# A change to a kernel

A Trainium2 kernel in raw Bass for eight cores. Each change is traced through the code before it is run; then its result is given, and at the end why.

## The reference

~~~python
import math
import jax, jax.numpy as jnp
from jax import lax
import numpy as np
D_MODEL = 2048
BATCH = 4
SEQ = 4096
DEPTH = 1
CHUNK = 64
Q_BLOCK = 128
EPS = 1e-6
NEG_INF = -1e30
ROPE_THETA = 10000.0
MLA_HEADS = 8
Q_LORA = 512
KV_LORA = 256
QK_NOPE = 128
QK_ROPE = 64
V_HEAD = 128
MLA_WIDTH = MLA_HEADS * V_HEAD
FOX_HEADS = 8
FOX_HEAD_DIM = 128
FOX_WIDTH = FOX_HEADS * FOX_HEAD_DIM
MIX_WIDTH = MLA_WIDTH + FOX_WIDTH
IN_SPLITS = (Q_LORA, KV_LORA, QK_ROPE, FOX_WIDTH, FOX_WIDTH, FOX_WIDTH, FOX_HEADS)
IN_DIM = sum(IN_SPLITS)
FFN_HIDDEN = ((8 * D_MODEL // 3 + 255) // 256) * 256
kernel_name = "hybrid_mla_fox_parallel_heads"
def rms_norm(x, g):
    xf = x.astype(jnp.float32)
    y = xf * lax.rsqrt(jnp.mean(xf * xf, axis=-1, keepdims=True) + EPS)
    return y.astype(x.dtype) * g
def apply_rope(x, cos, sin):
    half = x.shape[-1] // 2
    x1, x2 = x[..., :half], x[..., half:]
    return jnp.concatenate([x1 * cos - x2 * sin, x2 * cos + x1 * sin], axis=-1)
def block_attention(q, k, v, scale, causal_unit, log_decay=None):
    B, H, S, _ = q.shape
    dv = v.shape[-1]
    n_blocks = S // Q_BLOCK
    key_unit = jnp.arange(S) // causal_unit
    def one_block(i):
        start = i * Q_BLOCK
        q_i = lax.dynamic_slice_in_dim(q, start, Q_BLOCK, axis=2)
        t = start + jnp.arange(Q_BLOCK)
        s = jnp.einsum('bhqd,bhkd->bhqk', q_i, k).astype(jnp.float32) * scale
        if log_decay is not None:
            c_i = lax.dynamic_slice_in_dim(log_decay, start, Q_BLOCK, axis=2)
            s = s + c_i[..., :, None] - log_decay[..., None, :]
        allowed = key_unit[None, :] <= (t // causal_unit)[:, None]
        s = jnp.where(allowed, s, NEG_INF)
        p = jax.nn.softmax(s, axis=-1).astype(v.dtype)
        return jnp.einsum('bhqk,bhkd->bhqd', p, v)
    out = lax.map(one_block, jnp.arange(n_blocks))
    return out.transpose(1, 2, 0, 3, 4).reshape(B, H, S, dv)
def setup_inputs(seed: int = 0) -> dict:
    key = jax.random.key(seed)
    ks = jax.random.split(key, 20)
    def nrm(k, shape, fan_in):
        return jax.random.normal(k, shape, jnp.float32) * fan_in ** -0.5
    def gain(k, shape):
        return 1.0 + 0.02 * jax.random.normal(k, shape, jnp.float32)
    x = jax.random.normal(ks[0], (BATCH, SEQ, D_MODEL), jnp.float32)
    offset = jax.random.randint(ks[1], (BATCH,), 0, 4096, dtype=jnp.int32)
    positions = (jnp.arange(SEQ, dtype=jnp.int32)[None, :] + offset[:, None]).astype(jnp.int32)
    return {
        "x": x,
        "positions": positions,
        "g_attn_norm": gain(ks[2], (DEPTH, D_MODEL)),
        "w_in": nrm(ks[3], (DEPTH, D_MODEL, IN_DIM), D_MODEL),
        "b_forget": jax.random.uniform(ks[4], (DEPTH, FOX_HEADS), jnp.float32, 1.0, 4.0),
        "g_q_lat": gain(ks[5], (DEPTH, Q_LORA)),
        "w_uq": nrm(ks[6], (DEPTH, Q_LORA, MLA_HEADS * (QK_NOPE + QK_ROPE)), Q_LORA),
        "g_kv_lat": gain(ks[7], (DEPTH, KV_LORA)),
        "w_ukv": nrm(ks[8], (DEPTH, KV_LORA, MLA_HEADS * (QK_NOPE + V_HEAD)), KV_LORA),
        "g_out_mla": gain(ks[9], (DEPTH, MLA_WIDTH)),
        "g_out_fox": gain(ks[10], (DEPTH, FOX_WIDTH)),
        "w_out": nrm(ks[11], (DEPTH, MIX_WIDTH, D_MODEL), MIX_WIDTH),
        "g_ffn_norm": gain(ks[12], (DEPTH, D_MODEL)),
        "w_gate": nrm(ks[13], (DEPTH, D_MODEL, FFN_HIDDEN), D_MODEL),
        "w_up": nrm(ks[14], (DEPTH, D_MODEL, FFN_HIDDEN), D_MODEL),
        "w_down": nrm(ks[15], (DEPTH, FFN_HIDDEN, D_MODEL), FFN_HIDDEN),
        "g_final_norm": gain(ks[16], (D_MODEL,)),
    }
def reference(x, positions, g_attn_norm, w_in, b_forget, g_q_lat, w_uq, g_kv_lat,
              w_ukv, g_out_mla, g_out_fox, w_out, g_ffn_norm, w_gate, w_up, w_down,
              g_final_norm):
    B, S, _ = x.shape
    inv_freq = ROPE_THETA ** (-jnp.arange(0, QK_ROPE, 2, dtype=jnp.float32) / QK_ROPE)
    ang = positions.astype(jnp.float32)[..., None] * inv_freq
    cos = jnp.cos(ang)[:, :, None, :].astype(x.dtype)
    sin = jnp.sin(ang)[:, :, None, :].astype(x.dtype)
    split_idx = list(np.cumsum(IN_SPLITS)[:-1])
    for l in range(DEPTH):
        h = rms_norm(x, g_attn_norm[l])
        proj = h @ w_in[l]
        q_lat, kv_lat, k_rope, fq, fk, fv, f_logit = jnp.split(proj, split_idx, axis=-1)
        q = (rms_norm(q_lat, g_q_lat[l]) @ w_uq[l]).reshape(B, S, MLA_HEADS, QK_NOPE + QK_ROPE)
        q_nope, q_pe = q[..., :QK_NOPE], q[..., QK_NOPE:]
        q_pe = apply_rope(q_pe, cos, sin)
        kv = (rms_norm(kv_lat, g_kv_lat[l]) @ w_ukv[l]).reshape(B, S, MLA_HEADS, QK_NOPE + V_HEAD)
        k_nope, v_mla = kv[..., :QK_NOPE], kv[..., QK_NOPE:]
        k_pe = apply_rope(k_rope[:, :, None, :], cos, sin)
        k_pe = jnp.broadcast_to(k_pe, (B, S, MLA_HEADS, QK_ROPE))
        q_mla = jnp.concatenate([q_nope, q_pe], axis=-1).transpose(0, 2, 1, 3)
        k_mla = jnp.concatenate([k_nope, k_pe], axis=-1).transpose(0, 2, 1, 3)
        v_mla = v_mla.transpose(0, 2, 1, 3)
        o_mla = block_attention(q_mla, k_mla, v_mla, 1.0 / math.sqrt(QK_NOPE + QK_ROPE), CHUNK)
        o_mla = o_mla.transpose(0, 2, 1, 3).reshape(B, S, MLA_WIDTH)
        q_fox = fq.reshape(B, S, FOX_HEADS, FOX_HEAD_DIM).transpose(0, 2, 1, 3)
        k_fox = fk.reshape(B, S, FOX_HEADS, FOX_HEAD_DIM).transpose(0, 2, 1, 3)
        v_fox = fv.reshape(B, S, FOX_HEADS, FOX_HEAD_DIM).transpose(0, 2, 1, 3)
        log_f = jax.nn.log_sigmoid(f_logit.astype(jnp.float32) + b_forget[l].astype(jnp.float32))
        c = jnp.cumsum(log_f.transpose(0, 2, 1), axis=-1)
        o_fox = block_attention(q_fox, k_fox, v_fox, 1.0 / math.sqrt(FOX_HEAD_DIM), 1, c)
        o_fox = o_fox.transpose(0, 2, 1, 3).reshape(B, S, FOX_WIDTH)
        mixed = jnp.concatenate([rms_norm(o_mla, g_out_mla[l]), rms_norm(o_fox, g_out_fox[l])], axis=-1)
        x = x + mixed @ w_out[l]
        h2 = rms_norm(x, g_ffn_norm[l])
        x = x + (jax.nn.silu(h2 @ w_gate[l]) * (h2 @ w_up[l])) @ w_down[l]
    return rms_norm(x, g_final_norm)
~~~

## The kernel

This version passes the check below. Parts that the changes do not touch are left out, as marked.

~~~python
import contextlib
import math
import numpy as np
import concourse.bass as bass
import concourse.mybir as mybir
from concourse.bass_utils import run_bass_kernel_spmd
F32 = mybir.dt.float32
BF16 = mybir.dt.bfloat16
I32 = mybir.dt.int32
U8 = mybir.dt.uint8
AF = mybir.ActivationFunctionType
ALU = mybir.AluOpType
AX = mybir.AxisListType
D = 2048
S = 4096
NB = 32
NO = 16
FF = 5632
NCH = FF // 128
# ... lines 20 to 24 left out
ARENA_BYTES = 211968
# ... lines 26 to 37 left out
class Prog:
# ... lines 39 to 45 left out
    def op(self, eng, fn, reads=(), writes=(), dma_sem=None):
# ... lines 47 to 70 left out
        for b in reads:
            rl = self.state[b][1]
            if dma_sem is None:
                for i_ in range(len(rl)):
                    if rl[i_].eng == eng and rl[i_].dma_sem is None:
# ... lines 76 to 87 left out
    def emit(self):
        nc = self.nc
        sem_names = set()
        for e in ENGS:
            for o in self.ops[e]:
                if o.dma_sem is not None:
                    sem_names.add("d_" + o.dma_sem)
        sem_names = sorted(sem_names)
        all_names = ["e_" + e for e in ENGS] + sem_names
        with contextlib.ExitStack() as st:
            sems = {n: st.enter_context(nc.semaphore(n)) for n in all_names}
            cnt = {n: 0 for n in all_names}
            for e in ENGS:
                for o in self.ops[e]:
                    if o.dma_sem is not None:
                        n = "d_" + o.dma_sem
# ... lines 104 to 138 left out
class Arena:
    def __init__(self, P, arena_ap):
        self.P = P
# ... lines 142 to 147 left out
        self.cap = ARENA_BYTES
    def alloc(self, name, shape, dt, parts=128):
        self.uid += 1
        name = "%s#%d" % (name, self.uid)
        n = 1
        for s in shape:
            n *= s
        size = (n * _DTSZ[dt] + 63) // 64 * 64
        off = self.top
        self.top += size
        self.peak = max(self.peak, self.top)
        assert self.top <= self.cap, ("SBUF arena overflow", name, self.top)
        inh = []
        for (nm, o, s) in self.dead:
            if o < off + size and off < o + s:
                inh.extend(self.P.touch.get(nm, {}).values())
        self.P.inherit[name] = inh
        self.live.append((name, off, size))
        v = self.a[0:parts, off:off + n * _DTSZ[dt]].bitcast(dt)
        if len(shape) == 2:
            v = v.rearrange("p (a b) -> p a b", a=shape[0])
        elif len(shape) == 3:
            v = v.rearrange("p (a b c) -> p a b c", a=shape[0], b=shape[1])
        return name, v
    def at(self, name, shape, dt, off):
        self.uid += 1
        name = "%s#%d" % (name, self.uid)
        n = 1
        for s in shape:
            n *= s
        size = n * _DTSZ[dt]
        assert off % 64 == 0 and off + size <= ARENA_BYTES, (name, off, size)
        inh = []
        for (nm, o, s) in self.dead + self.live:
            if o < off + size and off < o + s:
                inh.extend(self.P.touch.get(nm, {}).values())
        self.P.inherit[name] = inh
        self.dead.append((name, off, size))
        v = self.a[:, off:off + size].bitcast(dt)
        if len(shape) == 2:
            v = v.rearrange("p (a b) -> p a b", a=shape[0])
        elif len(shape) == 3:
            v = v.rearrange("p (a b c) -> p a b c", a=shape[0], b=shape[1])
        return name, v
    def mark(self):
        return (self.top, len(self.live))
    def release(self, mark):
        top, nl = mark
        self.dead.extend(self.live[nl:])
        del self.live[nl:]
        self.top = top
def build_program():
    nc = bass.Bass("TRN2", target_bir_lowering=False)
    def din(name, shape, dt=F32):
        return nc.dram_tensor(name, list(shape), dt, kind="ExternalInput").ap()
    xT = din("xT", [8, 128, 16, 512])
    x_own = din("x_own", [S // 2, D])
# ... lines 205 to 214 left out
    w_out = din("w_out", [D, D])
    w_gate = din("w_gate", [D, FF])
    w_up = din("w_up", [D, FF])
    w_down = din("w_down", [FF, D])
# ... lines 219 to 223 left out
    g_fin = din("g_fin", [D])
# ... lines 225 to 229 left out
    dlt_d = din("c_dlt", [128, 2 * NO])
    maskM_d = din("c_maskM", [128, 512])
    maskF_d = din("c_maskF", [128, 512])
    out_d = nc.dram_tensor("out", [S // 2, D], F32, kind="ExternalOutput").ap()
    def scratch(name, shape, dt=BF16):
        return nc.dram_tensor(name, list(shape), dt, kind="Internal").ap()
    KTM = scratch("s_ktm", [8, 128, S])
    KTF = scratch("s_ktf", [8, 128, S])
    VM = scratch("s_vm", [S, 1024])
    VF = scratch("s_vf", [S, 1024])
    QTN = scratch("s_qtn", [8, 128, S // 2])
    QTP = scratch("s_qtp", [8, 64, S // 2])
    QTF = scratch("s_qtf", [8, 128, S // 2])
    OTS = scratch("s_ots", [16, 128, S // 2])
    KPE = scratch("s_kpe", [64, S])
    ROPE = scratch("s_rope", [3, 32, S], F32)
# ... lines 246 to 251 stand in the diff
        banks = [ps_all[:, i * 512:(i + 1) * 512] for i in range(8)]
        P = Prog(nc)
        A = Arena(P, arena_t[:])
        BK = [("ps", i) for i in range(8)]
        def bf_bank(i):
            return banks[i][:].bitcast(BF16).rearrange("p (a b) -> p a b", a=8)
        def dma(q, out, in_, reads, writes, sem):
            return P.op(q, lambda e: e.dma_start(out=out, in_=in_), reads=reads, writes=writes, dma_sem=sem)
        def mm(out, lhsT, rhs, start, stop, reads, writes):
            return P.op("pe", lambda e: e.matmul(out, lhsT=lhsT, rhs=rhs, start=start, stop=stop), reads=reads, writes=writes)
        def tr(out, in_, reads, writes):
            return P.op("pe", lambda e: e.transpose(out=out, in_=in_, identity=identb), reads=list(reads) + [k_identb], writes=writes)
        def act(out, in_, func, reads, writes, bias=None, scale=None, accum=None):
            kw = {}
            if bias is not None:
                kw["bias"] = bias
            if scale is not None:
                kw["scale"] = scale
            if accum is not None:
                kw["accum_out"] = accum
            return P.op("act", lambda e: e.activation(out=out, in_=in_, func=func, **kw), reads=reads, writes=writes)
        def amul(out, in_, c, reads, writes):
            return P.op("act", lambda e: e.mul(out=out, in_=in_, mul=c), reads=reads, writes=writes)
        def tcopy(eng, out, in_, reads, writes):
            if eng == "act":
                return P.op("act", lambda e: e.copy(out=out, in_=in_), reads=reads, writes=writes)
            return P.op(eng, lambda e: e.tensor_copy(out=out, in_=in_), reads=reads, writes=writes)
        def tt(eng, out, in0, in1, op, reads, writes):
            return P.op(eng, lambda e: e.tensor_tensor(out=out, in0=in0, in1=in1, op=op), reads=reads, writes=writes)
# ... lines 281 to 284 left out
        def stt(eng, out, in0, scalar, in1, op0, op1, reads, writes):
            return P.op(eng, lambda e: e.scalar_tensor_tensor(out=out, in0=in0, scalar=scalar, in1=in1, op0=op0, op1=op1), reads=reads, writes=writes)
        def memset(eng, ap, val, writes):
            return P.op(eng, lambda e: e.memset(ap, val), writes=writes)
# ... lines 289 to 294 left out
        k_epsb, epsb = A.alloc("epsb", [1], F32)
        k_oneb, oneb = A.alloc("oneb", [1], F32)
        k_hpib, hpib = A.alloc("hpib", [1], F32)
        k_rsa, rstd_att = A.alloc("rstd_att", [NO * 2], F32)
# ... lines 299 to 305 left out
        def rsqrt_mean(ssq_ap, k_ssq, n_feat, out_ap, k_out, width):
            o = cnt_sm[0] % 2
            cnt_sm[0] += 1
            lnv = lnv_all[:, o * 32:o * 32 + width]
            act(lnv, ssq_ap, AF.Ln, [k_ssq, k_epsb], [(k_lnv, o)], bias=epsb, scale=1.0 / n_feat)
            act(out_ap, lnv, AF.Exp, [(k_lnv, o)], [k_out], scale=-0.5)
# ... lines 312 to 360 left out
        k_wkl, wkl = A.alloc("wkl", [16, 384], BF16)
        off_kl = A.live[-1][1]
        k_wvf, wvf = A.alloc("wvf", [16, 1032], BF16)
        k_wql, wql = A.alloc("wql", [16, 512], BF16)
        off_ql = A.live[-1][1]
        k_wfq, wfq = A.alloc("wfq", [8, 16, 128], BF16)
        off_fq = A.live[-1][1]
        k_wfk, wfk = A.alloc("wfk", [8, 16, 128], BF16)
        off_fk = A.live[-1][1]
        k_hT, hT = A.alloc("hT", [2, 16, 512], BF16)
        off_h1 = A.live[-1][1] + 16384
        k_xs, xs = A.alloc("xs", [2, 4, 512], F32)
        off_xs = A.live[-1][1]
        k_sq, sq = A.alloc("sq", [2, 4, 512], BF16)
        off_sq = A.live[-1][1]
# ... lines 376 to 559 left out
        q0 = [lambda: st0.__setitem__("ql", u_ql(0)), lambda: u_Q(0, 0), lambda: u_qln(0, st0["ql"])]
        q0 += [lambda h=h: u_Q(0, h) for h in range(1, 8)]
        weave(q0, prep_units(2))
# ... lines 563 to 565 left out
        for f in lu[:6]:
            f()
        o_ = off_kl
        k_wkn, wkn = A.at("wkn", [2, 1024], BF16, o_)
        k_wkv, wkv = A.at("wkv", [2, 1024], BF16, o_ + 4096)
        k_wuqn, wuqn = A.at("wuqn", [4, 1024], BF16, o_ + 8192)
# ... lines 572 to 590 stand in the diff
        k_negc, negc = A.at("negc", [NB, 8], F32, o_ + 4608)
        k_maskF, maskF = A.at("maskF", [2, 2, 128], BF16, o_ + 5632)
        k_maskM, maskM = A.at("maskM", [2, 2, 128], F32, o_ + 7680)
        k_osb, osb = A.at("osb", [2, 4, 129], F32, o_ + 9728)
        k_rcb, rcb = A.at("rcb", [2, 4], F32, o_ + 13888)
        k_of, of32 = A.at("of32", [512], F32, o_ + 14336)
        o_ = off_xs
        k_trif, trif = A.at("trif", [128], F32, o_)
        k_onesf, onesf = A.at("onesf", [128], F32, o_ + 512)
        k_z, z = A.at("z", [NB, 8], F32, o_ + 1024)
        k_l, lpos = A.at("lpos", [NB, 8], F32, o_ + 2048)
        k_tb, tbc = A.at("tbc", [NB, 8], F32, o_ + 3072)
        k_pre, pre = A.at("pre", [NB, 8], F32, o_ + 4096)
        k_ps, psum_ = A.at("pairs", [NO, 8], F32, o_ + 5120)
# ... lines 605 to 613 stand in the diff
        dma("sp", maskM, maskM_d.rearrange("p (a b c) -> p a b c", a=2, b=2), [], [k_maskM], "c3")
        flog_keys = [(k_flog, n) for n in range(NB)]
        tt("dve", z, flog, bfg.unsqueeze(1).broadcast_to([128, NB, 8]), ALU.add, flog_keys + [k_bfg], [k_z])
        ts("dve", z, z, -80.0, None, ALU.max, None, [k_z], [k_z])
        act(lpos, z, AF.Exp, [k_z], [k_l], scale=-1.0)
        act(lpos, lpos, AF.Ln, [k_l, k_oneb], [k_l], bias=oneb, scale=1.0)
# ... lines 620 to 625 left out
        def c_chain1():
            lflat = lpos.rearrange("p n h -> p (n h)")
            bt, bo = nbank(), nbank()
            mm(banks[bt][:, 0:256], trif, lflat, True, True, [k_trif, k_l], [BK[bt]])
            mm(banks[bo][:, 0:256], onesf, lflat, True, True, [k_onesf, k_l], [BK[bo]])
            tcopy("dve", tbc.rearrange("p n h -> p (n h)"), banks[bo][:, 0:256], [BK[bo]], [k_tb])
# ... lines 632 to 642 left out
            for g in range(4):
                tt("dve", biasg[:, g], negc, Sx[:, 4 * g:4 * g + 1, :].broadcast_to([128, NB, 8]), ALU.subtract, [k_negc] + sxk, [(k_bg, g)])
                tt("dve", rel[:, :, 4 * g:4 * g + 4], Sx[:, 4 * g:4 * g + 1, :].broadcast_to([128, 4, 8]).rearrange("p i h -> p h i"),
                   negc[:, 8 * g:8 * g + 4, :].rearrange("p i h -> p h i"), ALU.subtract, [k_negc] + sxk, [(k_rel, g)])
            act(wrel.rearrange("p a h -> p h a"), rel, AF.Exp, [(k_rel, g) for g in range(4)], [k_wr])
        def c_chain2():
            b = nbank()
            P.op("pe", lambda e: e.transpose(out=banks[b][:, 0:128], in_=rel.rearrange("p h a -> p (h a)"), identity=identf),
                 reads=[(k_rel, g) for g in range(4)] + [k_identf], writes=[BK[b]])
            tcopy("dve", relT, banks[b][:, 0:128], [BK[b]], [k_relT])
            dma("sp", CB, relT, [k_relT], ["CB"], "cb")
# ... lines 654 to 657 left out
            f()
        c_chain2()
        o_ = off_fk
        k_cb, cb = A.at("cb", [2, S // 2], F32, o_)
        k_Q1, QT1 = A.at("QT1", [S // 2], BF16, o_ + 16384)
# ... lines 663 to 674 stand in the diff
        dma("sp", gout, g_out.partition_broadcast(128), [], [k_gout], "c12")
        memset("dve", kpeT[64:128, :], 0.0, [(k_kpeT, "z")])
        for sl in range(2):
            memset("dve", QP[64:128, sl, :], 0.0, [(k_QP, sl, "z")])
        VM_v = VM.rearrange("(n p) c -> p n c", p=128)
        VF_v = VF.rearrange("(n p) c -> p n c", p=128)
        HORD = list(range(8, 16)) + list(range(8))
        def head_loads(q, hi):
            if hi >= 16:
                return
            hh = HORD[hi]
            fox = hh >= 8
            h = hh % 8
            sl = hi % 2
            sx = q[0]
            kq, QT = QTs[sl]
# ... lines 691 to 700 stand in the diff
            else:
                dma(q, QP[0:64, sl, :], QTP[h], [("QTP", h // 2, g) for g in range(4)], [(k_QP, sl)], "QP%d%s" % (sl, sx))
        head_loads("pool", 0)
        head_loads("pool", 1)
        dma("pool", kpeT[0:64, :], KPE, [("KPE", t) for t in range(NT)], [k_kpeT], "kpe")
# ... lines 706 to 721 left out
        def m_qp(g, c, half):
# ... lines 723 to 726 left out
            dst, kd = ((qa, k_qa), (qb, k_qb))[half]
# ... lines 728 to 771 left out
        for hi, hh in enumerate(HORD):
            for g in (3, 2, 1, 0):
                ul = [(m, 0) for m in range(4 * g)] + [(4 * g + i, i) for i in range(4)]
                lst_ = []
                for (m, i) in ul:
                    dia = m >= 4 * g
# ... lines 778 to 786 left out
        for u in units:
# ... lines 788 to 791 left out
            u["pslot"] = slot_ % 8
# ... lines 793 to 795 left out
        def pks(u):
            return [(k_PT, u["pslot"] + j) for j in range(len(u["tys"]))]
        def t_qk(u):
            sl = u["hi"] % 2
            fox = u["hh"] >= 8
            kq, QT = QTs[sl]
            W = 512 - 128 * u["i"]
            q0 = u["g"] * 512 + 128 * u["i"]
# ... lines 804 to 810 stand in the diff
                    mm(banks[b][:, 0:W], kpeT[:, n * 128:(n + 1) * 128], QP[:, sl, q0:q0 + W], False, True,
                       [k_kpeT, (k_kpeT, "z"), (k_QP, sl), (k_QP, sl, "z")], [BK[b]])
        def t_sm(u):
            fox = u["hh"] >= 8
            h = u["hh"] % 8
            sl = u["hi"] % 2
            W = 512 - 128 * u["i"]
            q0 = u["g"] * 512 + 128 * u["i"]
            nt = len(u["tys"])
            s, p = u["slot"], u["pslot"]
            par = u["i"] % 2
            if fox:
                ty = u["tys"][0]
                n = blk_n(u["m"], ty)
                if u["dia"]:
                    tt("dve", banks[s][:, 0:W], banks[s][:, 0:W], cb[:, sl, q0:q0 + W], ALU.add, [BK[s], (k_cb, sl)], [BK[s]])
                act(PT[:, p, 0:W], banks[s][:, 0:W], AF.Exp, [BK[s], (k_bg, u["g"])], [(k_PT, p)], bias=biasg[:, u["g"], n, h:h + 1], scale=1.0)
            else:
                sv = ps_all[:, s * 512:(s + 2) * 512].rearrange("p (o q) -> p o q", o=2)
                if u["dia"]:
                    tt("dve", sv[:, :, 0:128], sv[:, :, 0:128], maskM[:, par], ALU.add, bks(u) + [k_maskM], bks(u))
                act(PT[:, p:p + 2, 0:W], sv[:, :, 0:W], AF.Exp, bks(u), pks(u))
# ... lines 833 to 835 left out
        def t_pv(u, step):
            hi, hh, g, i = u["hi"], u["hh"], u["g"], u["i"]
            sl = hi % 2
            fox = hh >= 8
            gs = gcount[0] % 2
            two = fox and g > 0
            if two and u["fdia"]:
                for j in range(2):
                    a = 4 * g + 2 * j
                    tt("dve", osb[:, gs, 2 * j:2 * j + 2, :], banks[4 + j][:, 0:258].rearrange("p (q d) -> p q d", q=2),
                       wrel[:, a:a + 2, hh - 8:hh - 7].broadcast_to([128, 2, 129]), ALU.mult, [BK[4 + j], k_wr], [(k_osb, gs, j)])
            for j, ty in enumerate(u["tys"]):
# ... lines 848 to 856 stand in the diff
            for j in range(2):
                bv = banks[4 + j][:, 0:258].rearrange("p (q d) -> p q d", q=2)
                if two:
                    tt("dve", osb[:, gs, 2 * j:2 * j + 2, :], bv, osb[:, gs, 2 * j:2 * j + 2, :], ALU.add, [BK[4 + j], (k_osb, gs, j)], [(k_osb, gs, j)])
                else:
                    tcopy("dve", osb[:, gs, 2 * j:2 * j + 2, :], bv, [BK[4 + j]], [(k_osb, gs, j)])
            ok = [(k_osb, gs, 0), (k_osb, gs, 1)]
            of3 = of32.rearrange("p (q d) -> p q d", q=4)
            os3 = osq.rearrange("p (q d) -> p q d", q=4)
            P.op("dve", lambda e, o=rcb[:, gs].unsqueeze(2), i_=osb[:, gs, :, 128:129]: e.reciprocal(out=o, in_=i_), reads=ok, writes=[(k_rcb, gs)])
            tt("dve", of3, osb[:, gs, :, 0:128], rcb[:, gs].unsqueeze(2).broadcast_to([128, 4, 128]), ALU.mult, ok + [(k_rcb, gs)], [k_of])
            tt("dve", obf[:, gs], of3, gout[:, hh * 128:(hh + 1) * 128].unsqueeze(1).broadcast_to([128, 4, 128]), ALU.mult, [k_of, k_gout], [(k_obf, gs)])
            tt("dve", osq, of32, of32, ALU.mult, [k_of], [k_sq2])
            P.op("dve", lambda e, o=ssq_att[:, 4 * g:4 * g + 4, hh]: e.tensor_reduce(out=o, in_=os3, axis=AX.X, op=ALU.add),
                 reads=[k_sq2], writes=[(k_ssa, g, hh)])
            def do_tr():
                b = fbank()
                bv = bf_bank(b)
# ... lines 875 to 885 stand in the diff
            for ty in u["tys"]:
                c += (W / 2.4 + 3) * (1 if u["hh"] >= 8 else 2) + (W // 128) * 57
            return c
# ... lines 889 to 894 stand in the diff
        nfox = sum(1 for u in units if u["hh"] >= 8)
        for step in range(U + 8):
            if step < U:
                t_qk(units[step])
                t_sm(units[step])
            if step == nfox:
                todo = range(nfox - 4, nfox)
            else:
                todo = [step - (4 if step < nfox else 2)]
            for v in todo:
                if 0 <= v < U and (step <= nfox or v >= nfox):
                    t_pv(units[v], step)
            while events and events[0][0] <= step:
                events.pop(0)[1]()
            if step < nfox:
                credit += act_cost(units[step]) - pe_cost(units[step])
                while fi < len(filler) and filler[fi][0] <= credit:
                    credit -= filler[fi][0]
                    filler[fi][1]()
                    fi += 1
            if step == nfox - 9:
# ... lines 916 to 1044 stand in the diff
    for j in range(8):
        r += [4 * j, 4 * j + 3] if par == 0 else [4 * j + 1, 4 * j + 2]
    return r
def key_order(par):
    ow, ot = own_blocks(par), own_blocks(1 - par)
    r = []
    for g in range(4):
        r += ow[4 * g:4 * g + 4] + ot[4 * g:4 * g + 4]
    return r
def _consts(par):
    ob, tb = own_blocks(par), own_blocks(1 - par)
# ... lines 1056 to 1058 left out
    dlt = np.zeros((2, NO), np.float32)
    for a in range(NO):
        dlt[0, a] = float(tb[a] < ob[a])
# ... lines 1062 to 1131 left out
~~~

## The check

Each version is built for the chip and then run in the instruction-level simulator with its race detector on. The run must end, and the outputs must be finite and agree with the reference within bounds. A version can fail by a data race, a semaphore race, a deadlock, NaN or inf, wrong values, a read of memory that it has not written, or a refusal by the build. The simulator fills memory that was never written with NaN and refuses most reads of bytes that still belong to an earlier tile.

## Change 1, to the kernel above

~~~diff
--- before.py
+++ after.py
@@ -246,6 +246,8 @@
     CB = scratch("s_cb", [128, 128], F32)
     KVN = scratch("s_kvn", [8, 128, 2, 512])
     QNT = scratch("s_qnt", [4, 128, 4, 512])
+    X1S = scratch("s_x1", [NO, 128, D], F32)
+    H2S = scratch("s_h2", [8, 128, 16, 128])
     with contextlib.ExitStack() as es:
         arena_t = es.enter_context(nc.sbuf_tensor("arena", [128, ARENA_BYTES], U8))
         ps_all = es.enter_context(nc.psum_tensor("bank", [128, 4096], F32))[:]
@@ -572,19 +574,25 @@
         k_wuqp, wuqp = A.at("wuqp", [4, 1024], BF16, o_ + 16384)
         k_kvn, kvn = A.at("kvn", [8, 2, 512], BF16, o_ + 24576)
         k_qnt, qnt = A.at("qnt", [4, 4, 512], BF16, o_ + 40960)
-        k_KT, KT = A.at("KT", [2, S], BF16, o_ + 57344)
-        k_V, V = A.at("V", [2, NB, 130], BF16, o_ + 73728)
-        k_Q0, QT0 = A.at("QT0", [S // 2], BF16, o_ + 90368)
+        kKT, KTb, kV, Vb = [], [], [], []
+        for sl in range(2):
+            k_, t_ = A.at("KT%d" % sl, [S], BF16, o_ + 57344 + sl * 20608)
+            kKT.append(k_)
+            KTb.append(t_)
+            k_, t_ = A.at("V%d" % sl, [NB, 130], BF16, o_ + 65536 + sl * 20608)
+            kV.append(k_)
+            Vb.append(t_)
+        k_Q0, QT0 = A.at("QT0", [S // 2], BF16, o_ + 73856)
         dma("pool", wkn, w_kn, [], [k_wkn], "wkn")
         dma("pool", wkv, w_kv, [], [k_wkv], "wkv")
         dma("pool", wuqn, w_uqn, [], [k_wuqn], "wuqn")
         dma("pool", wuqp, w_uqp, [], [k_wuqp], "wuqp")
         for t in range(NT):
-            dma("pool", kvn[:, t], KVN[t], [("KVN", t)], [(k_kvn, t)], "kvn%d" % t)
+            dma("pool", kvn[:, t], KVN[t], [("KVN", t)], [(k_kvn, t)], "wfq%d" % t)
         for g in range(4):
             dma("pool", qnt[:, g], QNT[g], [("QNT", g)], [(k_qnt, g)], "qnt%d" % g)
         for sl in range(2):
-            memset("dve", V[:, sl, :, 128:130], 1.0, [(k_V, sl, "ones")])
+            memset("dve", Vb[sl][:, :, 128:130], 1.0, [(kV[sl], "ones")])
         o_ = off_h1
         k_bg, biasg = A.at("biasg", [4, NB, 8], F32, o_)
         k_wr, wrel = A.at("wrel", [NO, 8], F32, o_ + 4096)
@@ -605,9 +613,6 @@
         k_Sx, Sx = A.at("Sx", [NO, 8], F32, o_ + 5632)
         k_rel, rel = A.at("rel", [8, NO], F32, o_ + 6144)
         k_relT, relT = A.at("relT", [128], F32, o_ + 6656)
-        k_sq2, osq = A.at("osq", [512], F32, o_ + 7168)
-        k_cq, cq = A.at("cq", [2, 512], F32, o_ + 9216)
-        k_obf, obf = A.at("obf", [2, 4, 128], BF16, o_ + 13312)
         dma("sp", trif, tri_d, [], [k_trif], "c2")
         dma("sp", onesf, ones_d, [], [k_onesf], "c2")
         dma("pool", maskF, maskF_d.rearrange("p (a b c) -> p a b c", a=2, b=2), [], [k_maskF], "c4")
@@ -663,12 +668,15 @@
         k_QP, QP = A.at("QP", [2, S // 2], BF16, o_ + 20480)
         k_gout, gout = A.at("gout", [D], F32, o_ + 28672)
         k_PT, PT = A.at("PT", [8, 512], BF16, o_ + 36864)
-        k_stg, stg = A.at("stg", [4, 512], BF16, o_ + 45056)
+        k_sq2, osq = A.at("osq", [512], F32, o_ + 45056)
+        k_obf, obf = A.at("obf", [2, 4, 128], BF16, o_ + 47104)
         o_ = off_sq
         k_OTh, OTh = A.at("OTh", [2, S // 2], BF16, o_)
-        k_vs2, vs2 = A.at("vs2", [2, 1024], BF16, o_ + 8192)
-        k_qa, qa = A.at("qa", [512], F32, o_ + 12288)
-        k_qb, qb = A.at("qb", [512], F32, o_ + 14336)
+        k_stg, stg = A.at("stg", [4, 512], BF16, off_xs)
+        k_vs2, vs2 = A.at("vs2", [2, 1024], BF16, off_xs + 4096)
+        k_cq, cq = A.at("cq", [2, 512], F32, off_xs + 8192)
+        k_qa, qa = A.at("qa", [512], F32, off_xs + 12288)
+        k_qb, qb = A.at("qb", [512], F32, off_xs + 14336)
         k_ssa, ssq_att = A.at("ssq_att", [NO, 16], F32, o_ + 16384)
         k_kpeT, kpeT = A.at("kpeT", [S], BF16, o_ + 17408)
         QTs = ((k_Q0, QT0), (k_Q1, QT1))
@@ -691,10 +699,10 @@
             KTsrc, Vsrc, Qsrc = (KTF, VF_v, QTF) if fox else (KTM, VM_v, QTN)
             ktag, vtag, qtag = ("KTF", "VF", "QTF") if fox else ("KTM", "VM", "QTN")
             for i in range(4):
-                dma(q, KT[:, sl, i * 1024:(i + 1) * 1024], KTsrc[h][:, i * 1024:(i + 1) * 1024],
-                    [(ktag, h, 2 * i), (ktag, h, 2 * i + 1)], [(k_KT, sl, i)], "KT%d_%d%s" % (sl, i, sx))
-                dma(q, V[:, sl, i * 8:(i + 1) * 8, 0:128], Vsrc[:, i * 8:(i + 1) * 8, h * 128:(h + 1) * 128],
-                    [(vtag, n) for n in range(i * 8, (i + 1) * 8)], [(k_V, sl, i)], "V%d_%d%s" % (sl, i, sx))
+                dma(q, KTb[sl][:, i * 1024:(i + 1) * 1024], KTsrc[h][:, i * 1024:(i + 1) * 1024],
+                    [(ktag, h, 2 * i), (ktag, h, 2 * i + 1)], [(kKT[sl], i)], "KT%d_%d%s" % (sl, i, sx))
+                dma(q, Vb[sl][:, i * 8:(i + 1) * 8, 0:128], Vsrc[:, i * 8:(i + 1) * 8, h * 128:(h + 1) * 128],
+                    [(vtag, n) for n in range(i * 8, (i + 1) * 8)], [(kV[sl], i)], "V%d_%d%s" % (sl, i, sx))
             dma(q, QT, Qsrc[h], [(qtag, h, g) for g in range(4)], [kq], "QT%d%s" % (sl, sx))
             if fox:
                 dma(q, cb[:, sl], CB[h * 16:(h + 1) * 16].rearrange("a t -> (a t)").partition_broadcast(128), ["CB"], [(k_cb, sl)], "cbl%d%s" % (sl, sx))
@@ -804,7 +812,7 @@
             for j, ty in enumerate(u["tys"]):
                 n = blk_n(u["m"], ty)
                 b = u["slot"] + j
-                mm(banks[b][:, 0:W], KT[:, sl, n * 128:(n + 1) * 128], QT[:, q0:q0 + W], True, fox and not u["dia"], [(k_KT, sl, n // 8), kq], [BK[b]])
+                mm(banks[b][:, 0:W], KTb[sl][:, n * 128:(n + 1) * 128], QT[:, q0:q0 + W], True, fox and not u["dia"], [(kKT[sl], n // 8), kq], [BK[b]])
                 if fox and u["dia"]:
                     mm(banks[b][:, 0:128], identb, maskF[:, u["i"] % 2, ty], False, True, [k_identb, k_maskF], [BK[b]])
                 if not fox:
@@ -848,9 +856,9 @@
                 n = blk_n(u["m"], ty)
                 for q in range(i, 4):
                     b = obank(q)
-                    mm(banks[b][:, (q % 2) * 129:(q % 2) * 129 + 129], PT[:, u["pslot"] + j, (q - i) * 128:(q - i + 1) * 128], V[:, sl, n, 0:129],
+                    mm(banks[b][:, (q % 2) * 129:(q % 2) * 129 + 129], PT[:, u["pslot"] + j, (q - i) * 128:(q - i + 1) * 128], Vb[sl][:, n, 0:129],
                        (u["first"] or two and u["fdia"]) and j == 0 and q % 2 == 0, j == len(u["tys"]) - 1 and q in u["stops"],
-                       [(k_PT, u["pslot"] + j), (k_V, sl, n // 8), (k_V, sl, "ones")], [BK[b]])
+                       [(k_PT, u["pslot"] + j), (kV[sl], n // 8), (kV[sl], "ones")], [BK[b]])
             if not u["last"]:
                 return
             gcount[0] += 1
@@ -875,11 +883,10 @@
                 for q in range(4):
                     tr(bv[:, q, :], obf[:, gs, q], [(k_obf, gs)], [BK[b]])
                 tcopy("dve", OTh[:, sl, g * 512:(g + 1) * 512], bv[:, 0:4, :].rearrange("p a b -> p (a b)"), [BK[b]], [(k_OTh, sl, g)])
-                if g == 0:
-                    dma("sp", OTS[hh], OTh[:, sl], [(k_OTh, sl, g_) for g_ in range(4)], [("OTS", hh)], "OTh%d" % sl)
+                dma("sp", OTS[hh][:, g * 512:(g + 1) * 512], OTh[:, sl, g * 512:(g + 1) * 512], [(k_OTh, sl, g)], [("OTS", hh, g)], "OTh%d_%d" % (sl, g))
             events.append((step + (6 if fox else 4), do_tr))
             if g == 0:
-                head_loads("sp", hi + 2)
+                head_loads("pool", hi + 2)
         def pe_cost(u):
             W = 512 - 128 * u["i"]
             c = 0
@@ -889,6 +896,39 @@
         def act_cost(u):
             W = 512 - 128 * u["i"]
             return 240 + 0.833 * W * len(u["tys"])
+        w_out_v = w_out.rearrange("(c p) n -> p c n", p=128)
+        OTS_v = OTS.rearrange("c d t -> d c t")
+        k_wo, wo = [], []
+        GORD = (3, 2, 1, 0)
+        k_OTg, OTg = [], []
+        k_xr, xr = [], []
+        k_gffn, gffn = None, None
+        def pre_wo():
+            for ct in range(4):
+                k_, t_ = A.at("wo%d" % ct, [16, 512], BF16, off_kl + ct * 16384 if ct < 3 else off_fk)
+                k_wo.append(k_)
+                wo.append(t_)
+                for q in range(4):
+                    dma("pool", t_[:, q * 4:(q + 1) * 4, :], w_out_v[:, q * 4:(q + 1) * 4, ct * 512:(ct + 1) * 512], [], [(k_, q)], ("wkl%d" % q, "wvf%d" % q, "wfk%d" % q, "wfk%d" % (4 + q))[ct])
+            for r in range(3):
+                k_, t_ = A.at("xr%d" % r, [D], F32, (off_xs, off_xs + 8192, off_sq + 8192)[r])
+                k_xr.append(k_)
+                xr.append(t_)
+                x_load(r)
+        def x_load(bi):
+            a = GORD[bi // 4] * 4 + bi % 4
+            r = bi % 3
+            dma("sp", xr[r], x_own[a * 128:(a + 1) * 128, :], [], [(k_xr[r], ct) for ct in range(4)], "xr%d" % r)
+        def ot_load(gi):
+            g = GORD[gi]
+            sl = gi % 2
+            if gi < 2:
+                k_, t_ = A.at("OTg%d" % sl, [16, 512], BF16, off_kl + 57344 + sl * 20608)
+                k_OTg.append(k_)
+                OTg.append(t_)
+            for i in range(2):
+                dma("pool", OTg[sl][:, i * 8:(i + 1) * 8, :], OTS_v[:, i * 8:(i + 1) * 8, g * 512:(g + 1) * 512],
+                    [("OTS", c, g) for c in range(i * 8, (i + 1) * 8)], [(k_OTg[sl], i)], "OTg%d_%d" % (sl, i))
         gcount = [0]
         fi, credit = 0, 0.0
         U = len(units)
@@ -916,129 +956,163 @@
                 while fi < len(filler):
                     filler[fi][1]()
                     fi += 1
+            if step == nfox + 20:
+                pre_wo()
+            if step == U - 16:
+                ot_load(0)
         while events:
             events.pop(0)[1]()
+        ot_load(1)
         A.release(p1_mark)
         A.release(attn_mark)
-        A.cap = ARENA_BYTES
-        k_ssum, ssum = A.alloc("ssum", [NO * 2], F32)
-        ssa_keys = [(k_ssa, g, hh) for g in range(4) for hh in range(16)]
-        P.op("dve", lambda e: e.tensor_reduce(out=ssum, in_=ssq_att.rearrange("p a (g h) -> p (a g) h", g=2), axis=AX.X, op=ALU.add),
-             reads=ssa_keys, writes=[k_ssum])
-        rsqrt_mean(ssum, k_ssum, 1024, rstd_att, k_rsa, NO * 2)
-        k_gffn, gffn = A.alloc("gffn", [D], F32)
-        k_gfin, gfin = A.alloc("gfin", [D], F32)
+        k_ssum, ssum = A.alloc("ssum", [4, 8], F32)
+        k_ss2, ss2 = A.alloc("ss2", [NO], F32)
+        k_rs2, rs2 = A.alloc("rs2", [NO], F32)
+        k_ss3, ss3 = A.alloc("ss3", [NO], F32)
+        k_rs3, rs3 = A.alloc("rs3", [NO], F32)
+        k_gffn, gffn = A.at("gffn", [D], F32, off_kl + 49152)
         dma("sp", gffn, g_ffn.partition_broadcast(128), [], [k_gffn], "c13")
-        dma("sp", gfin, g_fin.partition_broadcast(128), [], [k_gfin], "c14")
-        k_x1, x1 = A.alloc("x1", [8, D], F32)
-        k_h2T, h2T = A.alloc("h2T", [16, 1024], BF16)
-        k_ss2, ss2 = A.alloc("ss2", [8], F32)
-        k_rs2, rs2 = A.alloc("rs2", [8], F32)
-        k_ss3, ss3 = A.alloc("ss3", [8], F32)
-        k_rs3, rs3 = A.alloc("rs3", [8], F32)
-        OTS_v = OTS.rearrange("c d t -> d c t")
-        w_out_v = w_out.rearrange("(c p) n -> p c n", p=128)
+        k_h2T, h2T = A.at("h2T", [16, 1024], BF16, off_fk + 16384)
+        k_hn2, hn2 = A.at("hn2", [2, D], BF16, off_sq + 17408)
+        k_h2s, h2s = A.at("h2s", [2, 16, 128], BF16, off_sq)
+        k_w, wgu = [], []
+        for o in (off_h1, off_h1 + 4096, off_h1 + 8192, off_h1 + 12288, off_kl + 73856, off_sq + 25600):
+            k_, t_ = A.at("wgu", [16, 128], BF16, o)
+            k_w.append(k_)
+            wgu.append(t_)
         w_gate_v = w_gate.rearrange("(k p) n -> p k n", p=128)
         w_up_v = w_up.rearrange("(k p) n -> p k n", p=128)
+        NG = NCH // 4
+        def gu_load(c):
+            for j, wv in enumerate((w_gate_v, w_up_v)):
+                sl = 2 * (c % 3) + j
+                cc = c % NCH
+                dma("pool", wgu[sl], wv[:, :, cc * 128:(cc + 1) * 128], [], [k_w[sl]], "wgu%d" % sl)
+        uc = [0]
+        def out_mm(bi):
+            gi, i = bi // 4, bi % 4
+            a = GORD[gi] * 4 + i
+            g = GORD[gi]
+            ot, kot = OTg[gi % 2], k_OTg[gi % 2]
+            r = bi % 3
+            for ct in range(4):
+                bm, bf_ = ((0, 1), (2, 3), (4, 5))[uc[0] % 3]
+                uc[0] += 1
+                for c in range(16):
+                    b = bm if c < 8 else bf_
+                    mm(banks[b], ot[:, c, i * 128:(i + 1) * 128], wo[ct][:, c, :], c % 8 == 0, c % 8 == 7, [(kot, c // 8), (k_wo[ct], c // 4)], [BK[b]])
+                xs_ = xr[r][:, ct * 512:(ct + 1) * 512]
+                stt("dve", xs_, banks[bm], rstd_att[:, 2 * a:2 * a + 1], xs_, ALU.mult, ALU.add, [BK[bm], (k_rsa, g), (k_xr[r], ct)], [(k_xr[r], ct)])
+                stt("dve", xs_, banks[bf_], rstd_att[:, 2 * a + 1:2 * a + 2], xs_, ALU.mult, ALU.add, [BK[bf_], (k_rsa, g), (k_xr[r], ct)], [(k_xr[r], ct)])
+        def norm2(bi):
+            r, s_ = bi % 3, bi % 2
+            xk = [(k_xr[r], ct) for ct in range(4)]
+            dma("sp", X1S[bi], xr[r], xk, [("X1S", bi)], "x1s%d" % r)
+            act(hn2[:, s_], xr[r], AF.Square, xk, [(k_hn2, s_), (k_ss2, bi)], accum=ss2[:, bi:bi + 1])
+            rsqrt_mean(ss2[:, bi:bi + 1], (k_ss2, bi), D, rs2[:, bi:bi + 1], (k_rs2, bi), 1)
+            stt("dve", hn2[:, s_], xr[r], rs2[:, bi:bi + 1], gffn, ALU.mult, ALU.mult, xk + [(k_rs2, bi), k_gffn, (k_hn2, s_)], [(k_hn2, s_)])
+            if bi + 3 < NO:
+                x_load(bi + 3)
+        def norm2_tr(bi):
+            s_ = bi % 2
+            for half in range(2):
+                tb = 6 + half
+                bv = bf_bank(tb)
+                for kq in range(8):
+                    k = half * 8 + kq
+                    tr(bv[:, kq, :], hn2[:, s_, k * 128:(k + 1) * 128], [(k_hn2, s_)], [BK[tb]])
+                if bi < 8:
+                    dst, kd = h2T[:, half * 8:(half + 1) * 8, bi * 128:(bi + 1) * 128], (k_h2T, bi, half)
+                else:
+                    dst, kd = h2s[:, s_, half * 8:(half + 1) * 8, :], (k_h2s, s_, half)
+                tcopy("act" if half == 0 else "dve", dst, bv, [BK[tb]], [kd])
+            if bi >= 8:
+                dma("sp", H2S[bi - 8], h2s[:, s_], [(k_h2s, s_, 0), (k_h2s, s_, 1)], [("H2S", bi - 8)], "h2s%d" % s_)
+        for bi in range(NO):
+            if bi % 4 == 0:
+                g = GORD[bi // 4]
+                P.op("dve", lambda e, o=ssum[:, g], i_=ssq_att[:, 4 * g:4 * g + 4].rearrange("p a (q h) -> p (a q) h", q=2): e.tensor_reduce(out=o, in_=i_, axis=AX.X, op=ALU.add),
+                     reads=[(k_ssa, g, hh) for hh in range(16)], writes=[(k_ssum, g)])
+                rsqrt_mean(ssum[:, g], (k_ssum, g), 1024, rstd_att[:, 8 * g:8 * g + 8], (k_rsa, g), 8)
+            out_mm(bi)
+            if bi == 3:
+                ot_load(2)
+            if bi == 7:
+                ot_load(3)
+                for c in range(3):
+                    gu_load(c)
+            if bi >= 1:
+                norm2_tr(bi - 1)
+            norm2(bi)
+        k_x1, x1 = A.at("x1", [8, D], F32, off_kl)
+        k_wd, wd = A.at("wd", [8, D], BF16, off_kl + 78080)
+        k_aT, aT = A.at("aT", [2, 4, 1024], BF16, off_xs)
+        k_sg, sgt = A.at("sgt", [2, 512], F32, off_kl + 65536)
+        k_sq5, sq5 = A.at("sq5", [D], BF16, off_kl + 69632)
+        k_gfin, gfin = A.at("gfin", [D], F32, off_sq + 17408)
+        ucnt = [0]
+        dcnt = [0]
+        def wd_load(c):
+            cc = c % NCH
+            dma("pool", wd[:, c % 8, :], w_down[cc * 128:(cc + 1) * 128, :], [], [(k_wd, c % 8)], "wd%d" % (c % 8))
+        def ffn_unit(tg, c, tt_):
+            sl = 2 * (c % 3)
+            h2keys = [(k_h2T, i, hf) for i in range(tt_ * 4, tt_ * 4 + 4) for hf in range(2)]
+            bg, bu = ((0, 1), (2, 3), (4, 5))[ucnt[0] % 3]
+            ss = ucnt[0] % 2
+            ucnt[0] += 1
+            for j, b in enumerate((bg, bu)):
+                for k in range(16):
+                    mm(banks[b], wgu[sl + j][:, k, :], h2T[:, k, tt_ * 512:(tt_ + 1) * 512], k == 0, k == 15, [k_w[sl + j]] + h2keys, [BK[b]])
+            act(sgt[:, ss], banks[bg], AF.Silu, [BK[bg]], [(k_sg, ss)])
+            ga = (c // 4) % 2
+            tt("dve", aT[:, ga, c % 4, tt_ * 512:(tt_ + 1) * 512], sgt[:, ss], banks[bu], ALU.mult, [(k_sg, ss), BK[bu]], [(k_aT, ga, c % 4, tt_)])
+        def down(cs_, i):
+            for ct in range(4):
+                bk = 6 + dcnt[0] % 2
+                dcnt[0] += 1
+                for ci, c in enumerate(cs_):
+                    ga = (c // 4) % 2
+                    mm(banks[bk], aT[:, ga, c % 4, i * 128:(i + 1) * 128], wd[:, c % 8, ct * 512:(ct + 1) * 512], ci == 0, ci == len(cs_) - 1,
+                       [(k_aT, ga, c % 4, i // 4), (k_wd, c % 8)], [BK[bk]])
+                xs_ = x1[:, i, ct * 512:(ct + 1) * 512]
+                tt("dve", xs_, banks[bk], xs_, ALU.add, [BK[bk], (k_x1, i, ct)], [(k_x1, i, ct)])
+        def final(tg, i):
+            bi = tg * 8 + i
+            a = GORD[bi // 4] * 4 + bi % 4
+            xk = [(k_x1, i, ct) for ct in range(4)]
+            act(sq5, x1[:, i, :], AF.Square, xk, [k_sq5, (k_ss3, bi)], accum=ss3[:, bi:bi + 1])
+            rsqrt_mean(ss3[:, bi:bi + 1], (k_ss3, bi), D, rs3[:, bi:bi + 1], (k_rs3, bi), 1)
+            stt("dve", x1[:, i, :], x1[:, i, :], rs3[:, bi:bi + 1], gfin, ALU.mult, ALU.mult, xk + [(k_rs3, bi), k_gfin], xk)
+            dma("sp", out_d[a * 128:(a + 1) * 128, :], x1[:, i, :], xk, [("out", a)], "xo%d" % i)
+        def x1_load(tg):
+            for i in range(8):
+                dma("sp", x1[:, i, :], X1S[tg * 8 + i], [("X1S", tg * 8 + i)], [(k_x1, i, ct) for ct in range(4)], "xo%d" % i)
+        x1_load(0)
         for tg in range(2):
-            mo = A.mark()
-            k_OTg, OTg = A.alloc("OTg", [16, 1024], BF16)
-            k_wo, wo = A.alloc("wo", [2, 16, 512], BF16)
-            k_hn2, hn2 = A.alloc("hn2", [2, D], BF16)
-            k_sq4, sq4 = A.alloc("sq4", [D], BF16)
-            for i in range(4):
-                dma("sp", OTg[:, i * 4:(i + 1) * 4, :], OTS_v[:, i * 4:(i + 1) * 4, tg * 1024:(tg + 1) * 1024],
-                    [("OTS", c) for c in range(i * 4, (i + 1) * 4)], [(k_OTg, i)], "OTg%d" % i)
+            c0 = tg * NCH
+            for g in range(NG):
+                for cg in range(4):
+                    c = c0 + 4 * g + cg
+                    wd_load(c)
+                    for tt_ in range(2):
+                        ffn_unit(tg, c, tt_)
+                    if c + 3 < 2 * NCH:
+                        gu_load(c + 3)
+                    if c == 0:
+                        norm2_tr(NO - 1)
+                        dma("sp", gfin, g_fin.partition_broadcast(128), [], [k_gfin], "c14")
+                if 1 <= g < NG - 1:
+                    for i in range(8):
+                        down(range(c0 + 4 * g - 4, c0 + 4 * g), i)
+            if tg == 0:
+                for i in range(8):
+                    dma("sp", h2T[:, :, i * 128:(i + 1) * 128], H2S[i], [("H2S", i)], [(k_h2T, i, 0), (k_h2T, i, 1)], "h2l%d" % i)
             for i in range(8):
-                a = tg * 8 + i
-                dma("sp", x1[:, i, :], x_own[a * 128:(a + 1) * 128, :], [], [(k_x1, i, ct) for ct in range(4)], "xo%d" % i)
-            uc = 0
-            for ct in range(4):
-                ws = ct % 2
-                for q in range(4):
-                    dma("pool", wo[:, ws, q * 4:(q + 1) * 4, :], w_out_v[:, q * 4:(q + 1) * 4, ct * 512:(ct + 1) * 512], [], [(k_wo, ws, q)], "wo%d_%d" % (ws, q))
-                for i in range(8):
-                    a = tg * 8 + i
-                    bm, bf_ = ((0, 1), (2, 3), (4, 5))[uc % 3]
-                    uc += 1
-                    for c in range(8):
-                        mm(banks[bm][:, 0:512], OTg[:, c, i * 128:(i + 1) * 128], wo[:, ws, c, :], c == 0, c == 7, [(k_OTg, c // 4), (k_wo, ws, c // 4)], [BK[bm]])
-                    for c in range(8, 16):
-                        mm(banks[bf_][:, 0:512], OTg[:, c, i * 128:(i + 1) * 128], wo[:, ws, c, :], c == 8, c == 15, [(k_OTg, c // 4), (k_wo, ws, c // 4)], [BK[bf_]])
-                    xs = x1[:, i, ct * 512:(ct + 1) * 512]
-                    stt("dve", xs, banks[bm][:, 0:512], rstd_att[:, 2 * a:2 * a + 1], xs, ALU.mult, ALU.add, [BK[bm], k_rsa, (k_x1, i, ct)], [(k_x1, i, ct)])
-                    stt("dve", xs, banks[bf_][:, 0:512], rstd_att[:, 2 * a + 1:2 * a + 2], xs, ALU.mult, ALU.add, [BK[bf_], k_rsa, (k_x1, i, ct)], [(k_x1, i, ct)])
-            for i in range(8):
-                act(sq4, x1[:, i, :], AF.Square, [(k_x1, i, ct) for ct in range(4)], [k_sq4, (k_ss2, i)], accum=ss2[:, i:i + 1])
-            k_l2, lnv2 = A.alloc("lnv2", [8], F32)
-            act(lnv2, ss2, AF.Ln, [(k_ss2, i) for i in range(8)] + [k_epsb], [k_l2], bias=epsb, scale=1.0 / D)
-            act(rs2, lnv2, AF.Exp, [k_l2], [k_rs2], scale=-0.5)
-            for i in range(8):
-                s = i % 2
-                stt("dve", hn2[:, s], x1[:, i, :], rs2[:, i:i + 1], gffn, ALU.mult, ALU.mult, [(k_x1, i, ct) for ct in range(4)] + [k_rs2, k_gffn], [(k_hn2, s)])
-                for half in range(2):
-                    tb = 6 + half
-                    bv = bf_bank(tb)
-                    for kq in range(8):
-                        k = half * 8 + kq
-                        tr(bv[:, kq, :], hn2[:, s, k * 128:(k + 1) * 128], [(k_hn2, s)], [BK[tb]])
-                    tcopy("act" if half == 0 else "dve", h2T[:, half * 8:(half + 1) * 8, i * 128:(i + 1) * 128], bv, [BK[tb]], [(k_h2T, i, half)])
-            A.release(mo)
-            mf = A.mark()
-            k_wg, wg = A.alloc("wg", [3, 16, 128], BF16)
-            k_wu, wu = A.alloc("wu", [3, 16, 128], BF16)
-            k_wd, wd = A.alloc("wd", [8, D], BF16)
-            k_aT, aT = A.alloc("aT", [2, 4, 1024], BF16)
-            k_sg, sgt = A.alloc("sgt", [2, 512], F32)
-            h2keys = [[(k_h2T, i, hf) for i in range(tt_ * 4, tt_ * 4 + 4) for hf in range(2)] for tt_ in range(2)]
-            ucnt = [0]
-            dcnt = [0]
-            def ffn_units(g):
-                for cg in range(4):
-                    c = g * 4 + cg
-                    w3 = c % 3
-                    dma("pool", wg[:, w3], w_gate_v[:, :, c * 128:(c + 1) * 128], [], [(k_wg, w3)], "wg%d" % w3)
-                    dma("pool", wu[:, w3], w_up_v[:, :, c * 128:(c + 1) * 128], [], [(k_wu, w3)], "wu%d" % w3)
-                    dma("pool", wd[:, c % 8, :], w_down[c * 128:(c + 1) * 128, :], [], [(k_wd, c % 8)], "wd%d" % (c % 8))
-                    for tt_ in range(2):
-                        bg, bu = ((0, 1), (2, 3), (4, 5))[ucnt[0] % 3]
-                        ss = ucnt[0] % 2
-                        ucnt[0] += 1
-                        for k in range(16):
-                            mm(banks[bg][:, 0:512], wg[:, w3, k, :], h2T[:, k, tt_ * 512:(tt_ + 1) * 512], k == 0, k == 15, [(k_wg, w3)] + h2keys[tt_], [BK[bg]])
-                        for k in range(16):
-                            mm(banks[bu][:, 0:512], wu[:, w3, k, :], h2T[:, k, tt_ * 512:(tt_ + 1) * 512], k == 0, k == 15, [(k_wu, w3)] + h2keys[tt_], [BK[bu]])
-                        act(sgt[:, ss], banks[bg][:, 0:512], AF.Silu, [BK[bg]], [(k_sg, ss)])
-                        tt("dve", aT[:, g % 2, cg, tt_ * 512:(tt_ + 1) * 512], sgt[:, ss], banks[bu][:, 0:512], ALU.mult, [(k_sg, ss), BK[bu]], [(k_aT, g % 2, cg, tt_)])
-            def ffn_down(g):
-                for i in range(8):
-                    for ct in range(4):
-                        bk = 6 + dcnt[0] % 2
-                        dcnt[0] += 1
-                        for cg in range(4):
-                            c = g * 4 + cg
-                            mm(banks[bk][:, 0:512], aT[:, g % 2, cg, i * 128:(i + 1) * 128], wd[:, c % 8, ct * 512:(ct + 1) * 512], cg == 0, cg == 3,
-                               [(k_aT, g % 2, cg, i // 4), (k_wd, c % 8)], [BK[bk]])
-                        xs = x1[:, i, ct * 512:(ct + 1) * 512]
-                        tt("dve", xs, banks[bk][:, 0:512], xs, ALU.add, [BK[bk], (k_x1, i, ct)], [(k_x1, i, ct)])
-            NG = NCH // 4
-            for g in range(NG + 1):
-                if g < NG:
-                    ffn_units(g)
-                if g >= 1:
-                    ffn_down(g - 1)
-            k_sq5, sq5 = A.alloc("sq5", [D], BF16)
-            for i in range(8):
-                act(sq5, x1[:, i, :], AF.Square, [(k_x1, i, ct) for ct in range(4)], [k_sq5, (k_ss3, i)], accum=ss3[:, i:i + 1])
-            k_l3, lnv3 = A.alloc("lnv3", [8], F32)
-            act(lnv3, ss3, AF.Ln, [(k_ss3, i) for i in range(8)] + [k_epsb], [k_l3], bias=epsb, scale=1.0 / D)
-            act(rs3, lnv3, AF.Exp, [k_l3], [k_rs3], scale=-0.5)
-            for i in range(8):
-                a = tg * 8 + i
-                xk = [(k_x1, i, ct) for ct in range(4)]
-                stt("dve", x1[:, i, :], x1[:, i, :], rs3[:, i:i + 1], gfin, ALU.mult, ALU.mult, xk + [k_rs3, k_gfin], xk)
-                dma("sp", out_d[a * 128:(a + 1) * 128, :], x1[:, i, :], xk, [("out", a)], "xo%d" % i)
-            A.release(mf)
+                down(range(c0 + NCH - 8, c0 + NCH), i)
+                final(tg, i)
+            if tg == 0:
+                x1_load(1)
         return finish()
 def own_blocks(par):
     r = []
~~~

### Trace

1. Hunks in order.
- DRAM scratch `X1S` and `H2S` is added.
- `KT` and `V` split into per-slot tiles, and `QT0` moves. The `kvn` loads take semaphores `wfq%d`.
- `osq` and `obf` move to `off_fk+45056`. `stg`, `vs2`, `cq`, `qa`, `qb` move to `off_xs`.
- Readers and writers of K and V are renamed.
- `OTS` is stored per group g, with keys `("OTS", hh, g)`. `head_loads` moves from `sp` to `pool`.
- `pre_wo`, `x_load` and `ot_load` prefetch during attention.
- The tail is rewritten: out projection per 128-row block, spill to `X1S`/`H2S`, FFN with weights rotating across both halves.

2. Layout, with K = `off_kl`. `wvf` starts at K+12288, `wql` K+45312, `wfq` K+61696, `off_fk` = K+94464, `hT` K+127232, `off_h1` = K+143616, `off_xs` = K+160000, `off_sq` = K+176384. The new KT0 is 57344..65536 and V0 (8320 bytes) 65536..73856. QT0 is 73856..77952, KT1 77952..86144, V1 86144..94464, which is exactly `off_fk`. There is no overlap, offsets are multiples of 64, and the total range matches the old one.

3. Do `osq`/`obf` hit PT? PT ends at `off_fk+45056`. `osq` takes 2048 bytes and `obf` 2048, ending at 49152 = `off_h1`. That is exactly the old `stg` range.

4. `stg`, `vs2` and `cq` now lie over `trif`..`relT` (`off_xs`..+7168). Are those still read? The new `A.at` calls stand after `c_chain2()`, whose last read is `dma("sp", CB, relT, ...)`. `at` collects `P.touch` of dead and live overlaps, so those reads are inherited. Main-loop code reads `biasg` and `wrel`, which are at `off_h1`.

5. `kvn` on `wfq%d`: can an earlier weight wait be met by the new increment? `kvn` lies inside `wvf` (24576..40960), so its load inherits PE's last `wvf` read. The order of PE's earliest `wfq` wait against that read is in lines left out. In a multi-tile phase it comes before. The same holds more strongly for `wkl`, `wvf` and `wfk` reused by `wo` at step nfox+20.

6. `pre_wo` at nfox+20. `wo0..2` cover K..K+49152, over `wkn`..`qnt`. All fillers are emitted by step nfox-9, so their touches exist. `wo3` at `off_fk` (16384 bytes) covers `cb` exactly; `cb` is read only by fox `t_sm`, finished before nfox. `xr0` and `xr1` cover `stg`..`qb`, filler buffers. `xr2` at `off_sq+8192` ends at 16384, where `ssq_att` starts.

7. `ot_load(0)` at U-16 reads `("OTS", c, 3)` for all c and overwrites KT0/V0. An MLA head has 16+12+8+4 = 40 units. Head hi=15 (slot 1) starts at U-40, so head 14's last PV is emitted at about U-39. Head 15's g=3 ends at unit U-25, its PV at step U-23, and its event fires at U-19. The store is therefore emitted before U-16, and the keys exist. OTg0 spans 57344..73728, inside KT0+V0. `ot_load(1)` follows the draining of `events`, and the g=2 stores are emitted before it. Slots 2 and 3 are reloaded after `out_mm(3)` and `out_mm(7)`, with the same keys, so they wait for PE.

8. `alloc` of `ssum`, `ss2`, `rs2`, `ss3`, `rs3` comes to 128+4*64 = 384 bytes at the top of `attn_mark`. Could that be K and so overwrite `wo0`, already loaded? The placement of `attn_mark` is left out. Two distinct marks, and `flog`/`bfg` outliving phase 1, suggest a gap below K, but the printed lines do not settle it. Likewise `wgu[5]` ends at K+206080, needing K ≤ 5888 against 211968; the small persistent tiles printed are far below that.

9. Tail layout: `gffn` 49152..57344, between `wo2` and OTg0. `wgu[4]` 73856..77952, between OTg0's end 73728 and OTg1's start 77952. `h2T` is K+110848..143616, after `wo3`. `wgu[0..3]` fill `off_h1`..`off_xs`. `h2s` lies over OTh, `hn2` over `kpeT`, `wgu[5]` after it. During the projection nothing collides.

10. Block trips. bi=0: r=0, a=12, banks (0,1), (2,3), (4,5), (0,1); `c % 8 == 0` starts each bank's own group. `norm2(0)` stores `X1S[0]` and then `x_load(3)` refills `xr[0]`, a write that waits for the store, ACT and DVE readers. bi=9: `norm2_tr(8)` fills `h2s[0]` and stores `H2S[0]`. bi=15: r=0, no further load. `ssum[:, g]` order (a q) matches `rstd_att` 2a+q. `hn2` is written by Square and then by `stt`, with a listed dependency.

11. FFN tiles are created after bi=15's `norm2`, so `x1` (K..65536), `sgt`, `sq5`, `wd` (78080..110848) and `aT` (over `xr0`, `xr1`) inherit every reader. But `norm2_tr(15)` is emitted later, at c==0, and `gfin` overlaps `hn2` with inheritance taken before those transposes. Is the `gfin` DMA unordered against PE? On `sp`, just before it, stands `dma("sp", H2S[bi - 8], h2s[:, s_], [(k_h2s, s_, 0), (k_h2s, s_, 1)], ...)`. It waits for both copies, ACT from bank 6 and DVE from bank 7, and each follows its eight transposes. `sp` issues `gfin` after that wait, so the order holds.

12. Rotation: `gu_load(c+3)` writes slots 2*(c%3) just read by `ffn_unit(c)`, keyed. For tg=1, c0=44, slot 44%3=2 agrees on both sides, and cc=0. Downs: g=1..9 cover chunks 0..35, the last covers 36..43, in total 44. At g=10 `wd` slots 0..3 replace chunks 32..35, already consumed at g=9. `aT` slot 0 replaces group 8, also consumed. tg=1 starts in `aT` slot 1 and `wd` slots 4..7, after the final downs.

13. tg=1 input: `H2S[i]` overwrites `h2T` after all tg=0 FFN reads, with both half keys. `x1_load(1)` follows `final(0, i)` stores through the same `x1` keys. Output row a = `GORD[bi//4]*4+bi%4` matches `x_load`.

14. Operand legality: casting loads (`wo`, `wgu`, `wd`) are on `pool`, as the Trainium skill's DMA page requires of a cast. `sp` transfers keep their dtype. `stt` reads one PSUM tensor, and FFN's multiply one. Banks 6/7 shared by transposes and downs are keyed by `BK`.

15. `head_loads` on `pool`: emission position is unchanged and the keys are only renamed, and `wo` loads queued ahead wait only for earlier-emitted work, so no cycle forms. Removing the `s` semaphore variants offsets the new names.

16. Weighing: no fault follows from the printed lines. Remaining doubt is the hidden `attn_mark` and semaphore reuse. The riskiest new access is the `gfin` load over `hn2`, closed by the preceding `H2S` store's waits on `sp`. The forecast is a pass.

Verdict before the run: it passes the check (chance of passing: 77 in 100).

### Result

The version passed the check. It also gave the right result on a Trainium2 chip.

## Why change 1 passed

A near version produced NaN or inf:

~~~text
NonfiniteError: s_ots has 65536 nan elements, 12.5%
~~~

From that version to this one:

~~~diff
--- before.py
+++ after.py
@@ -959,5 +959,5 @@
             if step == nfox + 20:
                 pre_wo()
-            if step == U - 30:
+            if step == U - 16:
                 ot_load(0)
         while events:
~~~

The easiest place to break was the prefetch of attention output. `ot_load(0)` reads group 3 of all sixteen heads under keys `("OTS", c, g)`, and a key orders the load only if its store has been emitted.

The last head in `HORD` is 7, with 16+12+8+4 = 40 units from U-40. Its group 3 ends at unit U-25. `t_pv` runs two steps later, at U-23, and `events.append((step + (6 if fox else 4), do_tr))` puts the store at U-19. `if step == U - 16:` comes three steps later, so the load depends on that store.

With `if step == U - 30:` head 7's group 3 had no writer yet. The message fits. One load of eight heads covers 8*128*512 = 524288 elements, of which 65536 = 128*512, one head and one group, is 12.5%. That the head is 7 is likely; the message does not name it. The deciding rule comes from the code: dependencies follow emission order. The NaN for unwritten memory comes from the checker as described.

The trace in hindsight. The forecast was right. Step 7 decided it: it recounted 40 units, U-25, U-23 and U-19 against U-16, and the near version's message bears that out. Step 16 ranked the `gfin` load as riskiest; that access is sound as step 11 argues, through the `sp` wait.

Step 4 is false in "`stg`, `vs2` and `cq` now lie over `trif`..`relT`": `relT` ends at `off_xs`+7168, while `cq` starts at `off_xs`+8192. Step 7 is wrong in "Slots 2 and 3 are reloaded": `sl = gi % 2` gives only slots 0 and 1, and it is groups `gi` 2 and 3 that are loaded into them; the ordering it claims is unaffected.

Steps 5 and 8 rested on left-out lines: the reused `wfq%d` semaphores, and `attn_mark` with the size of what lies below K. The pass settles both for this version in the simulator, and the right chip result agrees.

To carry over. When a load from DRAM scratch is prefetched inside a software pipeline that emits stores through delayed events, count the step at which the last producer's store is emitted and require the load's step to be later, since a dependency key without a writer does not make the load wait for a store emitted after it.
